# A change to a kernel

A Trainium2 kernel in raw Bass. Each change is traced through the code before it is run; then its result is given, and at the end why.

## The inputs

From the reference program:

~~~python
D_MODEL = 1024
BATCH = 1
SEQ = 512
DEPTH = 2
GRID_W = 64
CTX_LEN = 256
FOUR_GROUPS = 4
FOUR_GC = D_MODEL // 8
FOUR_WIDTH = FOUR_GROUPS * FOUR_GC
NA_HEADS = 8
NA_HEAD_DIM = D_MODEL // 16
NA_WIDTH = NA_HEADS * NA_HEAD_DIM
NA_WIN_ROWS = 8
NA_WIN_COLS = 16
POOL_SIZES = (2, 4, 8, 16)
POOL_GC = D_MODEL // len(POOL_SIZES)
MLP_HIDDEN = 4 * D_MODEL
N_MOD = 6
RMS_EPS = 1e-6
N_EVEN = (DEPTH + 1) // 2
N_ODD = DEPTH // 2
DEPTH_2 = 1
ATTN_HEAD_DIM = 64
ATTN_Q_HEADS = 16
ATTN_KV_HEADS = 2
ATTN_GROUP = ATTN_Q_HEADS // ATTN_KV_HEADS
ATTN_WIDTH = ATTN_Q_HEADS * ATTN_HEAD_DIM
ATTN_KV_WIDTH = ATTN_KV_HEADS * ATTN_HEAD_DIM
WINDOW = 128
ATTN_BLOCK = 128
HGRN_EXPAND = 128
HGRN_HEADS = D_MODEL // HGRN_EXPAND
HGRN_K = HGRN_EXPAND
HGRN_V = D_MODEL // HGRN_HEADS
HGRN_KEY_WIDTH = HGRN_HEADS * HGRN_K
HGRN_WIDTH = HGRN_HEADS * HGRN_V
CHUNK = 64
FFN_HIDDEN = -(-(8 * D_MODEL) // (3 * 256)) * 256
EPS = 1e-6
NEG_INF = -1e30
IN_WIDTH = sum(IN_SPLITS)
def setup_inputs(seed=0):
    out = dict(first_inputs(seed))
    for name, value in second_inputs(seed + 1).items():
        if name != "x":
            out[name + "_2"] = value
    return out
def setup_inputs(seed=0):
    import zlib
    import numpy as np
    out = dict(_drawn_inputs(seed))
    spreads = {}
    factors = {'norm1_g': 5.946,
     'q_norm_g': 8.0,
     'k_norm_g': 8.0,
     'rpb': 8.0,
     'norm_mix_g_2': 4.952,
     'b_in_2': 8.0,
     'attn_sinks_2': 58.927,
     'hgrn_lb_logits_2': 8.0,
     'hgrn_norm_g_2': 8.0,
     'norm_ffn_g_2': 3.247}
    for name, (base, spread) in spreads.items():
        noise = np.random.default_rng([zlib.crc32(name.encode()), seed]).standard_normal(out[name].shape)
        drawn = base * np.exp(spread * noise) if base else spread * noise
        out[name] = __import__('jax').numpy.asarray(drawn.astype(out[name].dtype))
    for name, factor in factors.items():
        out[name] = (out[name] * factor).astype(out[name].dtype)
    return out
~~~

## The kernel

This version passes the check below. Parts that the changes do not touch are left out, as marked.

~~~python
from contextlib import ExitStack
import numpy as np
import concourse.bass as bass
from concourse import mybir
F32 = mybir.dt.float32
F32R = mybir.dt.float32r
ALU = mybir.AluOpType
ACT = mybir.ActivationFunctionType
AX_X = mybir.AxisListType.X
P = 128
D = 1024
KC = D // P
S = 512
# ... lines 14 to 18 left out
KB = 1024
NH, DH = 8, 64
# ... lines 21 to 27 left out
PLAN = [("v", 2), ("k", 2), ("q", 2), ("f", 2), ("wout", 4), ("mlp0", 32), ("pool", 4), ("mlp1", 32),
        ("aq", 4), ("akv", 1), ("ga", 8), ("hgrn", 16), ("gb", 8), ("wout2", 4), ("ffn", 34)]
FIRST, _at = {}, 0
for _name, _n in PLAN:
    FIRST[_name] = _at
# ... lines 33 to 50 left out
def build_program(nc, t):
    es = ExitStack()
    with es:
# ... lines 54 to 56 left out
        def at(name, shape, dt, offset):
            return nc.alloc_sbuf_tensor_at(name, shape, dt, offset=base + offset)
# ... lines 59 to 67 left out
        A = o
# ... lines 69 to 105 left out
        ff = at("ff", [P, 2, 2, S // 2], F32, RAW0 + 24 * KB)
        sc = at("sc", [P, 3, 2, S], F32, A + 68 * KB)
        pT = at("pT", [P, 2, 2, S], F32, A + 80 * KB)
        sq = at("sq", [P, 2, S], F32, A + 80 * KB)
        tt = at("tt", [P, 2, S], F32, A + 84 * KB)
        ysb = at("ysb", [P, 2, 4, P], F32, RAW0 + 12 * KB)
        cw = at("cw", [P, FG, 2 * P], F32, RAW0 + 8 * KB)
        sqs0 = at("sqs0", [P, S], F32, A + 88 * KB)
        sqs1 = at("sqs1", [P, S], F32, A + 72 * KB)
        mask = at("mask", [P, 3, 256], F32, RAW0 + 28 * KB)
        csilb = at("csilb", [P, D], F32, A + 88 * KB)
        rrow = at("rrow", [P, 2, P], F32, A + 74 * KB)
        xrow = at("xrow", [P, 2, P], F32, A + 73 * KB)
        ah = at("ah", [P, KC, S], F32R, A)
        al = at("al", [P, KC, S], F32R, A + 16 * KB)
        mh = at("mh", [P, KC, S], F32R, A + 32 * KB)
        ml = at("ml", [P, KC, S], F32R, A + 48 * KB)
        rsb = at("rsb", [P, S], F32, A + 78 * KB)
        ccol = at("ccol", [P, 2], F32, A + 77 * KB)
        srow = at("srow", [P, BC], F32, A + 75 * KB)
        r1 = at("r1", [P, 2, S], F32, A + 64 * KB)
        v1 = at("v1", [P, 2, S], F32, A + 68 * KB)
        prow = at("prow", [P, FG, BC], F32, A + 88 * KB)
        band = at("band", [P, 3, FG, 144], F32, A)
        zt = at("zt", [P, FG, 4, BC], F32, A + 16 * KB)
        aqT = at("aqT", [P, KC, S], F32, A + 32 * KB)
        akT = at("akT", [P, S], F32, A + 48 * KB)
        av = at("av", [P, 4, P], F32, A + 50 * KB)
        wmask = at("wmask", [P, 2, 256], F32, A + 52 * KB)
# ... lines 135 to 141 stand in the diff
        yh = at("yh", [P, KC, S], F32, A + 32 * KB)
        hq = at("hq", [P, 2, S], F32, A)
        hk = at("hk", [P, 2, S], F32, A + 4 * KB)
        hv = at("hv", [P, 2, 4, 2 * P], F32, A + 8 * KB)
        hg = at("hg", [P, 2, S], F32, A + 86 * KB)
        ex = at("ex", [P, 4, S], F32, A + 16 * KB)
        lf = at("lf", [P, S], F32, A + 24 * KB)
        cum = at("cum", [P, S], F32, A + 26 * KB)
        krt = at("krt", [P, 4, P], F32, A + 28 * KB)
        qb = at("qb", [P, S], F32, A + 30 * KB)
        att = at("att", [P, S], F32, A + 48 * KB)
        st = at("st", [P, 8, P], F32, A + 50 * KB)
        rmask = at("rmask", [P, S], F32, A + 54 * KB)
        cmask = at("cmask", [P, S], mybir.dt.uint32, A + 56 * KB)
        bhrow = at("bhrow", [P, HG_HEADS, P], F32, A + 58 * KB)
        osq = at("osq", [P, S], F32, A + 62 * KB)
        ort = at("ort", [P, S], F32, A + 80 * KB)
        sgm = at("sgm", [P, S], F32, A + 82 * KB)
        onum = at("onum", [P, S], F32, A + 84 * KB)
        gq0 = at("gq0", [P, 2, S], F32, A + 58 * KB)
        gq2 = at("gq2", [P, 2, S], F32, A + 48 * KB)
        gq3 = at("gq3", [P, 2, S], F32, A + 54 * KB)
        gs = at("gs", [P, 2, S], F32, A + 32 * KB)
        gz = at("gz", [P, 2, S], F32, A + 36 * KB)
        fin = at("fin", [P, KC, S], F32, A + 40 * KB)
        bank = [nc.alloc_psum_tensor(f"bank{i}", [P, S], F32) for i in range(8)]
        raw_full = [sem(f"raw_full{i}") for i in range(RAW)]
        split_hi, split_lo = sem("split_hi"), sem("split_lo")
        bank_full = [sem(f"bank_full{i}") for i in range(4)]
# ... lines 171 to 196 left out
        pt_full, pt_copied, o_full, o_hi, o_lo = sem("pt_full"), sem("pt_copied"), sem("o_full"), sem("o_hi"), sem("o_lo")
        square_ready, a_hi, a_lo = sem("square_ready"), sem("a_hi"), sem("a_lo")
        prow_full, prow_ready = sem("prow_full"), sem("prow_ready")
        band_in, yp_full, yp_free = sem("band_in"), sem("yp_full"), sem("yp_free")
        b2_in, lb_ready = sem("b2_in"), sem("lb_ready")
        s2_full, smax2, sink_in, p2_exp, p2_recip, p2_norm = (
            sem("s2_full"), sem("smax2"), sem("sink_in"), sem("p2_exp"), sem("p2_recip"), sem("p2_norm"))
        pt2_full, pt2_copied, o2_full, o2_hi, o2_lo = sem("pt2_full"), sem("pt2_copied"), sem("o2_full"), sem("o2_hi"), sem("o2_lo")
        merged_ready, ga_open = sem("merged_ready"), sem("ga_open")
        GB_GATE = (gq0, sg, gq2, gq3)
        hg_in, att_zero = sem("hg_in"), sem("att_zero")
        q_sig, f_sig, k_done, f_lin, f_log = sem("q_sig"), sem("f_sig"), sem("k_done"), sem("f_lin"), sem("f_log")
        cum_ready, diff_ready, ex_done, qd_done, kd_done, qb_done, kr_done = (
            sem("cum_ready"), sem("diff_ready"), sem("ex_done"), sem("qd_done"), sem("kd_done"), sem("qb_done"), sem("kr_done"))
        krt_full, krt_copied, att_full, att_done, upd_full, st_done, oh_full = (
            sem("krt_full"), sem("krt_copied"), sem("att_full"), sem("att_done"), sem("upd_full"), sem("st_done"), sem("oh_full"))
        osq_ready, osum_full, oroot_ready, orstd_ready, on_ready, on_gated, yh_ready = (
            sem("osq_ready"), sem("osum_full"), sem("oroot_ready"), sem("orstd_ready"), sem("on_ready"), sem("on_gated"), sem("yh_ready"))
        y_hi, y_lo, m_hi, m_lo = sem("y_hi"), sem("y_lo"), sem("m_hi"), sem("m_lo")
        gs_ready, gz_ready, zv_ready, z_hi, z_lo, out_ready = (
            sem("gs_ready"), sem("gz_ready"), sem("zv_ready"), sem("z_hi"), sem("z_lo"), sem("out_ready"))
        out_done = sem("out_done")
        S_BANKS = (4, 5, 0)
        def s_bank(i, e):
            return bank[S_BANKS[(2 * i + e) % 3]]
        def table_of(i):
            return 3 * (i // 4) + (0, 1, 1, 2)[i % 4]
        def table_last(t):
# ... lines 225 to 232 stand in the diff
        ones_h = con[:, C_ONH:C_ONH + P]
        ones_v = con[:, C_ONV:C_ONV + P]
        sel = con[:, C_SEL:C_SEL + 2]
        one_col = con[:, C_ONE:C_ONE + 1]
        eps_col = con[:, C_EPS:C_EPS + 1]
        epsq_col = con[:, C_EPSQ:C_EPSQ + 1]
        def f32(x):
            return x.bitcast(F32)
        def mod(layer, j, k):
            return modc[:, 48 * layer + 8 * j + k:48 * layer + 8 * j + k + 1]
        def place(b, per=0):
            if chunks_of(b, per) == 2:
                return b % 2, 2 * ((b - FIRST["pool"]) // 2)
            return b % 2, 0
        def bank_of(b, half):
            return 2 * (b % 2) + half
        def used(b, q=0, per=0):
            return b // 2 + (per // 2) * q if per else b // 2
        def count(b, q=0, per=0):
            return b + per * q if per else b
        def lows(b, quarter=4, q=0, per=0):
            return 4 * b + quarter + 4 * per * q if per else 4 * b + quarter
        def chunks_of(b, per=0):
            return 2 if not per and FIRST["pool"] <= b < FIRST["pool"] + 4 else KC
        def wait_block(eng, b, q=0, per=0):
            eng.wait_ge(bank_full[bank_of(b, 1)], used(b, q, per) + 1)
        HN = [("k", 0), ("k", 1), ("kc", 0), ("k", 2), ("k", 3), ("q", 0), ("q", 1), ("q", 2), ("q", 3), ("kc", 1)]
        HN_AFTER = {(3, -1): 0, (3, 0): 1, (3, 1): 2, (4, 0): 3, (4, 1): 4, (5, 0): 5, (5, 1): 6, (6, 0): 7, (6, 1): 8, (7, 0): 9}
# ... lines 261 to 332 left out
        def _(sp):
# ... lines 334 to 424 left out
            for j in range(5):
                load(b0 + j, t["w_att2"][j])
                if j == 3:
                    wait_block(sp, b0)
                    sp.dma_start(wmask[:], t["wmask"]).then_inc(b2_in, 16)
                    sp.dma_start(bvrow[:], t["bvrow"]).then_inc(b2_in, 16)
            for j in range(8):
                load(FIRST["ga"] + j, t["w_ga"][j] if j < 4 else t["w_ba"][j - 4])
# ... lines 433 to 455 left out
        def _(act):
            def split(b, q=0, per=0, part=None):
                s = b % RAW
                nk = chunks_of(b, per)
                if part == 1:
                    act.activation(wh[:, b % 2, nk // 2:nk], raw[:, s, nk // 2:nk], ACT.Copy).then_inc(split_hi, 4)
                    return
                act.wait_ge(raw_full[s], 16 * (b // RAW + 1) + 16 * (per // RAW) * q if per else 16 * (b // RAW + 1))
                slot, c = place(b, per)
                if (per or b >= 2) and not c:
                    act.wait_ge(bank_full[bank_of(b, 1)], used(b, q, per))
                if 2 <= b < 4:
                    act.wait_ge(ctx_full, b - 1)
                if part == 0:
                    act.activation(wh[:, b % 2, 0:nk // 2], raw[:, s, 0:nk // 2], ACT.Copy)
                    return
                act.activation(wh[:, slot, c:c + nk], raw[:, s, 0:nk], ACT.Copy).then_inc(split_hi, 4)
            def squares(name, src, ks, n=S):
                i = NORM[name]
                for k in ks:
# ... lines 476 to 481 left out
            def plain_highs(name, ks):
                for k in ks:
# ... lines 484 to 487 left out
            def statistics(name, ks):
                for k in ks:
# ... lines 490 to 497 left out
            def highs(name, shift, hi, n=S):
                for k in range(KC):
                    if name in EARLY and k in (4, 5):
                        split(THIRD[name], part=k - 4)
                    act.wait_ge(t_ready, 8 * FULL[name] + k + 1)
                    if shift is None:
                        ins = act.activation(hi[:, k, :], tt[:, k % 2, 0:n], ACT.Copy)
# ... lines 505 to 515 left out
            def rows_out(u):
                act.wait_ge(rows_full, u + 1)
                act.activation(modrow[:, u % 2, :], bank[4 + u % 2][:, 0:2 * P], ACT.Copy).then_inc(rows_copied, 1)
            def squares_ctx(ks):
                for k in ks:
# ... lines 521 to 523 left out
            split(0)
            for k in range(KC):
                if k < KC - 1:
                    rows_out(k + 1)
                if k == 7:
                    split(1)
# ... lines 530 to 540 left out
            def hn_root(i):
# ... lines 542 to 544 left out
                if HN[i][0] == "q":
                    act.activation(tt[:, i % 2], bank[6][:], ACT.Sqrt, bias=epsq_col, scale=float(DH)).then_inc(hroot_ready, 1)
                else:
                    act.activation(tt[:, i % 2], bank[6][:], ACT.Sqrt, bias=eps_col).then_inc(hroot_ready, 1)
            for b in range(8):
                if b:
                    split(b + 1)
                if b in (1, 2):
                    act.wait_ge(ctx_full, b)
                    act.activation(vc[:, :, BC * (b - 1):BC * b], bank[3 + b][:].rearrange("p (a n) -> p a n", a=2), ACT.Copy).then_inc(ctx_free, 1)
# ... lines 555 to 557 left out
                for half in range(2):
# ... lines 559 to 565 left out
                    if b < 2:
                        act.wait_ge(bank_full[bi], used(b) + 1)
                        act.activation(vnat[:, 2 * half:2 * half + 2, BC * b:BC * b + BC],
                                       bank[bi][:].rearrange("p (a n) -> p a n", a=2), ACT.Copy).then_inc(bank_free[bi], 1)
                    if b >= 6:
# ... lines 571 to 573 left out
                        act.activation(fT[:, 2 * (b - 6) + half, :], bank[bi][:], ACT.Copy).then_inc(bank_free[bi], 1)
            def y_copy(g):
# ... lines 576 to 578 left out
                act.activation(ysb[:, g % 2], bank[1][:].rearrange("p (a n) -> p a n", a=4), ACT.Copy).then_inc(y_ready, 1)
            def sine_copy(g):
# ... lines 581 to 583 left out
                act.activation(sine[:], bank[1][:, DFT_SIN:S], ACT.Copy).then_inc(sine_ready, 1)
            def four_high(g):
                act.wait_ge(four_ready, g + 1)
                act.activation(uh[:, g, :], four[:], ACT.Copy).then_inc(four_hi, 1)
# ... lines 588 to 593 left out
            def copy_pt(i):
                if i >= 2:
                    act.wait_ge(o_full, i - 1)
                for e in range(2):
                    act.wait_ge(pt_full, 2 * i + e + 1)
                    act.activation(pT[:, i % 2, e, :], bank[6 + e][:], ACT.Copy).then_inc(pt_copied, 1)
            def o_high(hp):
                act.wait_ge(o_full, 4 * hp + 4)
                act.activation(uh[:, 4 + hp, :].rearrange("p (r w c) -> p w r c", r=ROWS, c=QC),
                               bank[2 + hp % 2][:].rearrange("p (w r c) -> p w r c", r=ROWS, c=QC), ACT.Copy).then_inc(o_hi, 1)
# ... lines 604 to 618 left out
            for b in range(8, 12):
                split(b + 1)
# ... lines 621 to 623 left out
            split(FIRST["mlp0"] + 1)
            statistics("mlp0", (7,))
            root("mlp0")
            def mlp(layer, after):
                b0 = FIRST[f"mlp{layer}"]
                def group(q, last=False, first=False):
                    for j in range(8):
                        for half in range(2 if j < 4 else 0):
                            bi, m = bank_of(b0 + j, half), 2 * j + half
                            if first and j == 0:
# ... lines 634 to 641 left out
                        if (not last or j < 7) and not (first and j == 0):
                            split(b0 + j + 2, q, 8)
                        if last and j >= 4:
                            if j < 7:
                                statistics(after, (2 * (j - 4), 2 * (j - 4) + 1))
                            else:
                                statistics(after, (6,))
                                split(b0 + 33)
                                statistics(after, (7,))
                group(0, first=True)
# ... lines 652 to 657 left out
            def shift_row(i):
                act.wait_ge(prow_full, i + 1)
                act.activation(prow[:, 2 * i:2 * i + 2, :], bank[4 + i][:].rearrange("p (a n) -> p a n", a=2), ACT.Copy).then_inc(prow_ready, 1)
            split(b0 + 2)
# ... lines 662 to 664 left out
            split(b0 + 3)
# ... lines 666 to 669 left out
            split(FIRST["mlp1"])
            for k in range(KC):
                if k == 2:
                    split(FIRST["mlp1"] + 1)
                pool_squares(k)
            root("mlp1")
            highs("mlp1", lambda k: mod(1, 3, k), uh)
            mlp(1, "mix2")
            root("mix2")
            highs("mix2", None, uh)
            act.wait_ge(lb_ready, 1)
            act.activation(lbs[:, 0, :], lbs[:, 0, :], ACT.Sigmoid).then_inc(lb_ready, 1)
            b0 = FIRST["aq"]
            for j in range(5):
                for half in range(2 if j < 4 else 1):
                    bi = bank_of(b0 + j, half)
                    out, col = (aqT[:, 2 * j + half, :], V_BQ + 2 * j + half) if j < 4 else (akT[:], V_BK)
                    if j == 0:
                        act.wait_ge(bank_free[bi], used(b0) + 1)
                        act.activation(out, tt[:, half], ACT.Identity, bias=vec[:, col:col + 1]).then_inc(first_done, 1)
                        continue
                    act.wait_ge(bank_full[bi], used(b0 + j) + 1)
                    act.activation(out, bank[bi][:], ACT.Identity, bias=vec[:, col:col + 1]).then_inc(bank_free[bi], 1)
                if j:
                    split(b0 + j + 2)
            def exp2(i):
                w = keys2(i % 4)
                act.wait_ge(sink_in, 3 * (i // 4) + min(i % 4, 2) + 1)
                if i >= 2:
                    act.wait_ge(pt2_full, i - 1)
                for e in range(2):
                    act.wait_ge(smax2, 2 * i + e + 1)
                    act.activation(pn2[:, i % 2, e, 0:w + 1], sc2[:, i % 2, e, 0:w + 1], ACT.Exp, scale=-1.0, bias=stat[:, 3 + 10 * (i % 2), e:e + 1],
# ... lines 703 to 724 stand in the diff
                for half in range(2):
                    m = 2 * j + half
                    act.wait_ge(bank_free[bank_of(FIRST["ga"] + 3, 1)], used(FIRST["ga"] + 3) + 1)
                    act.activation(merged[:, m, :], merged[:, m, :], ACT.Sigmoid).then_inc(ga_open, 1)
                if j < 3:
                    split(FIRST["ga"] + 6 + j)
            def gate_b(g):
                b = FIRST["gb"] + g
                for half in range(2):
                    bi, m = bank_of(b, half), 2 * g + half
                    act.wait_ge(bank_full[bi], used(b) + 1)
                    act.activation(GB_GATE[g][:, half], bank[bi][:], ACT.Sigmoid, bias=vec[:, V_BGB + m:V_BGB + m + 1]).then_inc(bank_free[bi], 1)
            def head_exps(n):
                act.wait_ge(diff_ready, 2 * n + 1)
                act.activation(ex[:, 1], ex[:, 0], ACT.Exp, scale=-1.0).then_inc(ex_done, 1)
                act.activation(ex[:, 0], ex[:, 0], ACT.Exp).then_inc(ex_done, 1)
                if n:
                    act.wait_ge(st_done, 7 * n)
                    act.wait_ge(qb_done, n)
                act.activation(ex[:, 2], cum[:], ACT.Exp).then_inc(ex_done, 1)
                act.wait_ge(diff_ready, 2 * n + 2)
                act.activation(ex[:, 3], ex[:, 3], ACT.Exp).then_inc(ex_done, 1)
            def head_gate(n):
                b, half = g_block(n), n % 2
                act.wait_ge(bank_full[bank_of(b, half)], used(b) + 1)
                if n >= 2:
                    act.wait_ge(yh_ready, n - 1)
                act.activation(hg[:, n % 2], bank[bank_of(b, half)][:], ACT.Sigmoid, bias=vec[:, V_BHG + n:V_BHG + n + 1]).then_inc(bank_free[bank_of(b, half)], 1)
# ... lines 753 to 758 left out
            def head_turned(n):
# ... lines 760 to 762 left out
                act.activation(krt[:].rearrange("p a n -> p (a n)"), bank[4][:], ACT.Copy).then_inc(krt_copied, 1)
# ... lines 764 to 787 left out
            for half in range(2):
                act.wait_ge(bank_free[bank_of(FIRST["ga"] + 7, half)], used(FIRST["ga"] + 7) + 1)
            for p in periods(1):
                if is_head(p - 2):
                    head_root(p - 2)
                split(qf_block(p) + 1)
# ... lines 794 to 804 left out
                split(qf_block(p) + 2)
# ... lines 806 to 813 left out
            for k in range(KC):
                if k == 3:
                    split(FIRST["gb"] + 3)
                act.wait_ge(yh_ready, k + 1)
                act.activation(ah[:, k, :], yh[:, k, :], ACT.Copy).then_inc(y_hi, 1)
            gate_b(1)
            for g in (2, 3):
                gate_b(g)
                split(FIRST["gb"] + 2 + g)
            for k in range(KC):
                if k % 2 == 0 and k < 6:
                    split(FIRST["gb"] + 6 + k // 2)
                act.wait_ge(merged_ready, k + 1)
                act.activation(uh[:, k, :], merged[:, k, :], ACT.Copy).then_inc(m_hi, 1)
            for j in range(4):
                split(FIRST["wout2"] + j + 1)
# ... lines 830 to 832 left out
            split(FIRST["ffn"] + 1)
# ... lines 834 to 845 left out
            for j in range(24):
                if j % 12 < 8 and j % 2 == 0:
                    gate_units(j, j - 4 * (j // 12))
                if j:
                    split(b0 + j + 2)
            for j in range(10):
                if j < 6 and j % 2 == 0:
                    gate_units(24 + j, 16 + j)
                if j < 8:
                    split(b0 + 24 + j + 2)
# ... lines 856 to 861 left out
        def _(pool):
            def split(b, q=0, per=0):
                pool.wait_ge(split_hi, lows(b, 4, q, per))
                nk = chunks_of(b, per)
                slot, c = place(b, per)
                for k in range(0, nk, 2):
                    pool.tensor_tensor(wl[:, slot, c + k:c + k + 2], raw[:, b % RAW, k:k + 2], f32(wh[:, slot, c + k:c + k + 2]), ALU.subtract).then_inc(split_lo, 8 // nk)
            def add_squares(name, ks, n=S):
                i, sqs = NORM[name], norm_sqs(name)
                for k in ks:
# ... lines 872 to 881 left out
            split(0)
            split(1)
# ... lines 884 to 907 left out
            for b in range(2, 8):
                split(b)
# ... lines 910 to 921 left out
            split(8)
# ... lines 923 to 929 left out
            for b in range(8, 12):
                split(b + 1)
# ... lines 932 to 934 left out
            def mlp(layer, after):
                def group(q, last=False):
                    for j in range(8):
                        split(FIRST[f"mlp{layer}"] + j + 1, q, 8)
# ... lines 939 to 945 left out
            for b in range(FIRST["pool"], FIRST["pool"] + 4):
                split(b + 1)
            mlp(1, "mix2")
            for b in range(FIRST["aq"], FIRST["hgrn"]):
                split(b + 1)
            with pool.Fori(0, 4) as q:
                for j in range(4):
                    split(FIRST["hgrn"] + j + 1, q, 4)
            for b in range(FIRST["gb"], FIRST["ffn"]):
                split(b + 1)
# ... lines 956 to 959 left out
            with pool.Fori(0, 2) as q:
                for j in range(12):
                    split(FIRST["ffn"] + j + 1, q, 12)
            for j in range(10):
                if j < 9:
                    split(FIRST["ffn"] + 24 + j + 1)
# ... lines 966 to 969 left out
        def _(pe):
            def passes(out, ah_, al_, bh, bl, first, last):
                pe.matmul(out, ah_, bh, start=first, stop=False)
# ... lines 973 to 994 left out
            def product_by_token(b, first=0, nk=KC, ready=None):
                c = place(b)[1]
                for half in range(2):
# ... lines 998 to 1000 left out
                    for a in range(2):
                        tok = slice(P * (2 * half + a), P * (2 * half + a) + P)
                        for k in range(nk):
                            if half == 0 and a == 0:
                                if ready:
                                    ready(first + k)
                                if k % 2 == 0:
                                    pe.wait_ge(split_lo, lows(b, k // 2 + 1 if nk == KC else 4))
                            last = passes(bank[bi][:, BC * a:BC * a + BC], uh[:, first + k, tok], ul[:, first + k, tok], wh[:, b % 2, c + k, :], wl[:, b % 2, c + k, :], k == 0, k == nk - 1)
# ... lines 1010 to 1013 left out
            def rows(out, src, first, last):
                for a in range(S // P):
                    ins = pe.matmul(out[32 * a:32 * a + 32, 0:P], ones_v[:, 0:32], src[:, P * a:P * a + P], start=first, stop=last, skip_group_check=True)
# ... lines 1017 to 1175 left out
            def fourier_y(g):
# ... lines 1177 to 1181 left out
                for part in range(2):
                    for a in range(2):
                        o = 2 * P * part + P * a
                        last = pe.matmul(bank[1][:, o:o + P], ff[:, g % 2, part, P * a:P * a + P], cw[:, g, P * part:P * part + P], start=True, stop=True)
                        if part and not a:
                            pe.matmul(bank[1][0:1, o:o + P], fT[:, g, 256:257], cw[:, g, 0:P], start=True, stop=True)
                last.then_inc(y_full, 1)
            def fourier_out(g, part):
                y, cosine = ysb[:, g % 2], bank[1][:, 0:DFT_SIN]
                if part == 0:
# ... lines 1192 to 1199 left out
            def fourier_step(i):
# ... lines 1201 to 1204 left out
                for part in range(2):
                    if i - 1 - part in Y_STEP:
                        fourier_out(Y_STEP[i - 1 - part], part)
# ... lines 1208 to 1278 left out
            def mlp(layer):
                b0, i = FIRST[f"mlp{layer}"], NORM[f"mlp{layer}"]
                def group(q, first=False):
                    for j in range(8):
                        if first and j == 0:
                            first_product(f"mlp{layer}", b0)
                        elif j < 4:
                            product(b0 + j, uh, ul, q, 8, ready=normed(f"mlp{layer}") if j == (1 if first else 0) else None)
# ... lines 1287 to 1303 left out
            def pool_product(g):
                product_by_token(b0 + g, first=2 * g, nk=2, ready=lambda k: pe.wait_ge(xlo_ready, 8 * PLAIN["pool"] + k + 1))
# ... lines 1306 to 1334 left out
            for m in range(2, KC):
                pool_band(m)
                if m == 5:
                    shift_columns(1)
            mlp(1)
            b0 = FIRST["aq"]
            first_product("mix2", b0)
            for j in range(1, 4):
                product(b0 + j, uh, ul, ready=normed("mix2") if j == 1 else None)
            def half_and_half(b, first_by_token, q=0, per=0):
                pe.wait_ge(split_lo, lows(b, 4, q, per))
                for half in range(2):
                    bi = bank_of(b, half)
                    w = slice(P * half, P * half + P)
                    pe.wait_ge(bank_free[bi], used(b, q, per))
                    if half == (0 if first_by_token else 1):
                        for a in range(4):
                            tok = slice(P * a, P * a + P)
                            for k in range(KC):
                                last = passes(bank[bi][:, P * a:P * a + P], uh[:, k, tok], ul[:, k, tok], wh[:, b % 2, k, w], wl[:, b % 2, k, w], k == 0, k == KC - 1)
                    else:
                        for k in range(KC):
                            last = passes(bank[bi][:], wh[:, b % 2, k, w], wl[:, b % 2, k, w], uh[:, k, :], ul[:, k, :], k == 0, k == KC - 1)
                    last.then_inc(bank_full[bi], 1)
            half_and_half(b0 + 4, False)
            def scores2(i):
                c, n = ITEMS2[i]
                if i == 0:
                    for b in range(b0, b0 + 5):
# ... lines 1364 to 1375 stand in the diff
                if i >= 1:
                    pe.wait_ge(pt2_copied, i)
                for e in range(2):
                    for a in range(keys2(ITEMS2[i][1]) // P):
                        last = pe.transpose(bank[6][:, 2 * P * e + P * a:2 * P * e + P * a + P], pn2[:, i % 2, e, P * a:P * a + P], ident)
                last.then_inc(pt2_full, 1)
            def values2(i):
                c, n = ITEMS2[i]
                if n == 0 and c >= 2:
                    pe.wait_ge(o2_lo, c - 1)
                pe.wait_ge(pt2_copied, i + 1)
# ... lines 1387 to 1393 stand in the diff
                b, half = FIRST["ga"] + g // 2, g % 2
                if i % 4 == 0:
                    pe.wait_ge(split_lo, lows(b))
                    if g:
                        pb = FIRST["ga"] + (g - 1) // 2
                        pe.wait_ge(bank_free[bank_of(pb, (g - 1) % 2)], used(pb) + 1)
                w = slice(P * half, P * half + P)
                for k in (2 * (i % 4), 2 * (i % 4) + 1):
# ... lines 1402 to 1419 stand in the diff
            def attend(n):
                pe.wait_ge(qd_done, n + 1)
                pe.wait_ge(kd_done, n + 1)
                pe.wait_ge(ex_done, 4 * n + 4)
                if n:
                    pe.wait_ge(on_ready, n)
                    pe.wait_ge(osq_ready, n)
                for a in range(4):
                    w = slice(P * a, P * a + P)
                    last = pe.matmul(bank[5][:, w], ex[:, 1, w], ex[:, 0, w], start=True, stop=True)
                last.then_inc(att_full, 1)
                pe.wait_ge(kr_done, n + 1)
                if n:
                    pe.wait_ge(oroot_ready, n)
                for a in range(4):
                    last = pe.transpose(bank[4][:, P * a:P * a + P], ex[:, 3, P * a:P * a + P], ident)
                last.then_inc(krt_full, 1)
            def updates(n):
                pe.wait_ge(krt_copied, n + 1)
                for half in range(2):
                    pe.wait_ge(bank_free[bank_of(v_block(n), half)], used(v_block(n)) + 1)
                for j in range(7):
                    r = slice(64 * (j % 2), 64 * (j % 2) + 64)
                    last = pe.matmul(bank[6 + j % 2][:, P * (j // 2):P * (j // 2) + P], krt[r, j // 2, :],
                                     hv[r, n // 2 % 2, j // 2, P * (n % 2):P * (n % 2) + P], start=True, stop=True)
                last.then_inc(upd_full, 1)
            def outputs(n):
                pe.wait_ge(att_done, n + 1)
                pe.wait_ge(qb_done, n + 1)
# ... lines 1449 to 1509 left out
        def _(dve):
# ... lines 1511 to 1555 left out
            def plain_lows(name, ks):
                hi, lo = plain(name)
                for k in ks:
# ... lines 1559 to 1571 left out
            def mod_dot(m, q=0, per=0, halves=(0, 1)):
                part, col = mod_part(m), mdot[:, m % 2]
                dve.wait_ge(mraw_full[m % 2], 16 * (m // 2 + 1) + 8 * per * q if per else 16 * (m // 2 + 1))
                for a in halves:
                    dve.tensor_tensor_reduce(part[:, a], part[:, a], csilb[:], 1.0, 0.0, ALU.mult, ALU.add, col[:, a:a + 1]).then_inc(mdot_done, 1)
# ... lines 1577 to 1692 left out
            def mlp(layer, after):
                b0, n0 = FIRST[f"mlp{layer}"], 32 * layer
                def group(q, last=False, first=False):
                    for j in range(8):
                        if first and j == 0:
                            first_scale(f"mlp{layer}", b0)
                        if first and layer == 0:
# ... lines 1700 to 1703 left out
                        if first and j == 4:
                            dve.wait_ge(mcol_ready, 16)
                        for half in range(2):
# ... lines 1707 to 1714 left out
                            if first and j == 0:
# ... lines 1716 to 1722 left out
                group(0, first=True)
# ... lines 1724 to 1758 left out
            pooled(1)
            plain_lows("mlp1", (0, 1))
            pool_out(3)
            pooled(2)
            dve.wait_ge(srow_full, 2)
            dve.tensor_copy(srow[:], bank[7][:, 0:BC]).then_inc(srow_ready, 1)
            for m in range(3, KC):
                pooled(m)
                plain_lows("mlp1", (m - 1,))
                if m == 6:
                    dve.wait_ge(ccol_full, 2)
                    dve.tensor_copy(ccol[:], bank[7][:, BC:BC + 2]).then_inc(ccol_ready, 1)
            plain_lows("mlp1", (KC - 1,))
            norm_factor("mlp1")
            norm("mlp1", h, lambda k: gm[:, 4, k:k + 1], lambda k: mod(1, 3, k), uh, ul)
            mlp(1, "mix2")
            dve.tensor_tensor(lbs[:, 0, :], vec[:, V_LB:V_LB + 8], vec[:, V_LB + 8:V_LB + 16], ALU.subtract).then_inc(lb_ready, 1)
            dve.tensor_scalar(lbs[:, 2, :], vec[:, V_BHF:V_BHF + 8], -1.0, None, ALU.mult).then_inc(lb_ready, 0 + 1)
            norm_factor("mix2")
            norm("mix2", h, lambda k: vec[:, V_MIX + k:V_MIX + k + 1], None, uh, ul)
            dve.wait_ge(lb_ready, 3)
            dve.tensor_scalar(lbs[:, 1, :], lbs[:, 0, :], -1.0, 1.0, ALU.mult, ALU.add).then_inc(lb_ready, 1)
            first_scale("mix2", FIRST["aq"])
            b = FIRST["aq"] + 4
            dve.wait_ge(b2_in, 32)
            dve.wait_ge(bank_full[bank_of(b, 1)], used(b) + 1)
            dve.tensor_tensor(av[:], bank[bank_of(b, 1)][:].rearrange("p (a n) -> p a n", a=4),
                              bvrow[:].rearrange("p (a n) -> p a n", a=1).to_broadcast([P, 4, P]), ALU.add).then_inc(bank_free[bank_of(b, 1)], 1)
            sinks = vec[:, V_SINK:V_SINK + 16].rearrange("p (e c) -> p c e", e=2)
            def row_max2(i):
                c, n = ITEMS2[i]
                dve.wait_ge(s2_full, i + 1)
                if i >= 2:
                    dve.wait_ge(p2_exp, 2 * (i - 1))
                w = keys2(n)
                if n < 3:
# ... lines 1795 to 1801 stand in the diff
                dve.reciprocal(stat[:, 9 + 10 * (i % 2), :], stat[:, 7 + 10 * (i % 2), :]).then_inc(p2_recip, 1)
                dve.wait_ge(p2_recip, i + 1)
                for e in range(2):
                    w = keys2(ITEMS2[i][1])
                    dve.tensor_scalar(pn2[:, i % 2, e, 0:w], pn2[:, i % 2, e, 0:w], stat[:, 9 + 10 * (i % 2), e:e + 1], None, ALU.mult).then_inc(p2_norm, 1)
            def o2_low(c):
                dve.wait_ge(o2_hi, c + 1)
                dve.tensor_tensor(al[:, c, :], bank[c % 2][:], f32(ah[:, c, :]), ALU.subtract).then_inc(o2_lo, 1)
            def gate_out(g):
# ... lines 1811 to 1826 stand in the diff
                    b, m = FIRST["ga"] + 4 + j, 2 * j + half
                    bi = bank_of(b, half)
                    dve.wait_ge(bank_full[bi], used(b) + 1)
                    dve.wait_ge(ga_open, m + 1)
                    dve.tensor_tensor(merged[:, m, :], bank[bi][:], merged[:, m, :], ALU.mult).then_inc(bank_free[bi], 1)
            def merged_low(k):
                dve.wait_ge(m_hi, k + 1)
                dve.tensor_tensor(ul[:, k, :], merged[:, k, :], f32(uh[:, k, :]), ALU.subtract).then_inc(m_lo, 1)
            def second_branch():
                for j in range(4):
                    for half in range(2):
                        b, m = FIRST["gb"] + 4 + j, 2 * j + half
                        bi = bank_of(b, half)
                        dve.wait_ge(bank_full[bi], used(b) + 1)
                        if half == 0:
                            dve.wait_ge(bank_free[bank_of(FIRST["gb"] + j, 1)], used(FIRST["gb"] + j) + 1)
                        if m >= 2:
                            dve.wait_ge(merged_ready, m - 1)
                        dve.tensor_tensor(mt[:, half], bank[bi][:], GB_GATE[j][:, half], ALU.mult).then_inc(bank_free[bi], 1)
                        dve.wait_ge(bank_free[bi], used(b) + 1)
                        dve.tensor_tensor(merged[:, m, :], merged[:, m, :], mt[:, half], ALU.add).then_inc(merged_ready, 1)
                        if m:
                            merged_low(m - 1)
                merged_low(KC - 1)
            def head_out(n):
                b = g_block(n)
                dve.wait_ge(on_ready, n + 1)
                dve.wait_ge(bank_free[bank_of(b, n % 2)], used(b) + 1)
                dve.tensor_tensor(onum[:], onum[:], hg[:, n % 2], ALU.mult).then_inc(on_gated, 1)
# ... lines 1856 to 2004 left out
def layout(i):
# ... lines 2006 to 2020 left out
    pairs = (np.arange(8)[:, None, None] + 8 * np.arange(2)[None, :, None]) * DH + np.arange(DH)
    pairs = pairs.reshape(-1)
    w, b = i["w_in_2"][0], i["b_in_2"][0]
    aq, akv, hq, hf, hi, hg, ga, gb = (slice(x, y) for x, y in zip((0, 1024, 1280, 2304, 3328, 4352, 5376, 6400), (1024, 1280, 2304, 3328, 4352, 5376, 6400, 7424)))
    t["vecs"] = np.concatenate([by_feature(x) for x in (
        i["norm1_g"], i["norm2_g"], np.tile(i["q_norm_g"][0], 2), np.tile(i["k_norm_g"][0], 2), i["norm_mix_g_2"], i["norm_ffn_g_2"],
        i["norm_final_g_2"], i["pool_scale"], i["hgrn_norm_g_2"], b[aq][pairs], b[1024:1152], b[ga], b[gb], b[hq], b[hf], b[hg],
# ... lines 2028 to 2031 left out
    t["w_ga"], t["w_gb"] = blocks(w[:, ga]), blocks(w[:, gb])
# ... lines 2033 to 2048 left out
    con[:64, C_ONH:C_ONH + 64] = con[64:, C_ONH + 64:C_ONH + 128] = 1 / DH
    con[:, C_ONE] = 1
    con[:, C_EPS] = EPS
    con[:, C_EPSQ] = EPS * DH
# ... lines 2053 to 2085 left out
    t["wmask"] = np.stack([np.where(k <= q, 0, 8 * NEG), np.where((k > q) & (k <= q + P), 0, 8 * NEG)], axis=1).astype(f)
# ... lines 2087 to 2101 left out
~~~

## The check

Each version is built for the chip and then run in the instruction-level simulator with its race detector on. The run must end, and the outputs must be finite and agree with the reference within bounds. A version can fail by a data race, a semaphore race, a deadlock, NaN or inf, wrong values, a read of memory that it has not written, or a refusal by the build. The simulator fills memory that was never written with NaN and refuses most reads of bytes that still belong to an earlier tile. The race detector takes semaphore waits and drains, with what follows from them, as order. Queue order serves between TensorE's matmuls and transposes, except in the row-tile case below; on another engine it does not order a compute instruction's write after an earlier compute instruction's read, whatever the distance. It also counts as data races, when nothing orders them, two engines on one PSUM bank and 32-partition quadrant, reads included; two matmuls from different row tiles of one tiling mode into one bank and quadrant; and two Pool instructions in which different Q7 cores both read or both write the same 16 partitions, the cores being counted from each operand's start partition. A wait on an engine's compute instruction covers its earlier compute instructions. Most reads of SBUF or PSUM bytes last written under another tensor's name are refused, padding included.

## Change 1, to the kernel above

~~~diff
--- before.py
+++ after.py
@@ -135,7 +135,7 @@
         bvrow = at("bvrow", [P, P], F32, A + 54 * KB)
         sc2 = at("sc2", [P, 2, 2, 260], F32, A + 55 * KB)
         pn2 = at("pn2", [P, 2, 2, 260], F32, A + 59 * KB + 256)
-        pT2 = at("pT2", [P, 2, S], F32, A + 80 * KB)
+        pT2 = at("pT2", [P, 4, S], F32, A + 80 * KB)
         merged = at("merged", [P, KC, S], F32, A + 64 * KB)
         sg = at("sg", [P, 2, S], F32, A + 80 * KB)
         mt = at("mt", [P, 2, S], F32, A + 84 * KB)
@@ -225,8 +225,10 @@
             return 4 * (t // 3) + (0, 2, 3)[t % 3]
         DOT_STEP = {2: (6, 0), 3: (6, 1), 6: (7, 0), 7: (7, 1), 10: (8, 0), 11: (8, 1), 14: (9, 0), 15: (9, 1)}
         Y_STEP = {1: 0, 5: 1, 9: 2, 13: 3}
-        S2_BANKS = [(4, 5), (2, 3)]
         ITEMS2 = [(c, n) for c in range(KC) for n in range(4)]
+        def s2_part(i, e):
+            n = i % 4
+            return bank[((4, 5), (2, 3))[n // 2][e]][:, 2 * P * (n % 2):2 * P * (n % 2) + keys2(n)]
         def keys2(n):
             return 2 * P if n else P
         ident = con[:, C_ID:C_ID + P]
@@ -703,22 +705,26 @@
                                    accum_out=stat[:, 7 + 10 * (i % 2), e:e + 1]).then_inc(p2_exp, 1)
             def copy_pt2(i):
                 act.wait_ge(pt2_full, i + 1)
-                if i >= 2:
-                    act.wait_ge(o2_full, i - 1)
+                if i >= 4:
+                    act.wait_ge(o2_full, i - 3)
                 w = keys2(ITEMS2[i][1])
-                act.activation(pT2[:, i % 2].rearrange("p (e n) -> p e n", e=2)[:, :, 0:w], bank[6][:].rearrange("p (e n) -> p e n", e=2)[:, :, 0:w], ACT.Copy).then_inc(pt2_copied, 1)
+                act.activation(pT2[:, i % 4].rearrange("p (e n) -> p e n", e=2)[:, :, 0:w], bank[6][:].rearrange("p (e n) -> p e n", e=2)[:, :, 0:w], ACT.Copy).then_inc(pt2_copied, 1)
             def o2_high(c):
                 act.wait_ge(o2_full, 4 * c + 4)
                 act.activation(ah[:, c, :], bank[c % 2][:], ACT.Copy).then_inc(o2_hi, 1)
-            for i in range(len(ITEMS2) + 2):
-                if i >= 2:
-                    copy_pt2(i - 2)
-                if i < len(ITEMS2):
-                    exp2(i)
-                if i >= 8 and i % 4 == 0:
-                    o2_high(i // 4 - 2)
-                if i >= 8 and i % 8 in (2, 3) and i < len(ITEMS2):
-                    split(FIRST["ga"] + 1 + i // 8, part=i % 8 - 2)
+            for c in range(KC):
+                exp2(4 * c)
+                exp2(4 * c + 1)
+                if c >= 2 and c % 2 == 0:
+                    split(FIRST["ga"] + 1 + c // 2)
+                if c:
+                    o2_high(c - 1)
+                copy_pt2(4 * c)
+                exp2(4 * c + 2)
+                copy_pt2(4 * c + 1)
+                exp2(4 * c + 3)
+                copy_pt2(4 * c + 2)
+                copy_pt2(4 * c + 3)
             o2_high(KC - 1)
             split(FIRST["ga"] + 5)
             for j in range(4):
@@ -1364,12 +1370,12 @@
                         for half in range(2):
                             pe.wait_ge(bank_free[bank_of(b, half)], used(b) + 1)
                     pe.wait_ge(first_done, 2 * EARLY["mix2"] + 2)
-                if i >= 2:
-                    pe.wait_ge(smax2, 2 * (i - 1))
+                if i >= 4:
+                    pe.wait_ge(smax2, 2 * (i - 3))
                 ks = P * max(0, n - 1)
                 for e in range(2):
                     r = slice(64 * e, 64 * e + 64)
-                    last = pe.matmul(bank[S2_BANKS[i % 2][e]][:, 0:keys2(n)], aqT[r, c, P * n:P * n + P], akT[r, ks:ks + keys2(n)], start=True, stop=True)
+                    last = pe.matmul(s2_part(i, e), aqT[r, c, P * n:P * n + P], akT[r, ks:ks + keys2(n)], start=True, stop=True)
                 last.then_inc(s2_full, 1)
             def turn2(i):
                 pe.wait_ge(p2_norm, 2 * (i + 1))
@@ -1387,7 +1393,7 @@
                 for e in range(2):
                     for a in range(keys2(n) // P):
                         last = pe.matmul(bank[c % 2][64 * e:64 * e + 64, P * n:P * n + P], av[:, max(0, n - 1) + a, 64 * e:64 * e + 64],
-                                         pT2[:, i % 2, P * (2 * e + a):P * (2 * e + a) + P], start=(a == 0), stop=(a == keys2(n) // P - 1))
+                                         pT2[:, n, P * (2 * e + a):P * (2 * e + a) + P], start=(a == 0), stop=(a == keys2(n) // P - 1))
                 last.then_inc(o2_full, 1)
             def gate_part(i):
                 g = i // 4
@@ -1402,18 +1408,17 @@
                     last = passes(bank[7][:], wh[:, b % 2, k, w], wl[:, b % 2, k, w], uh[:, k, :], ul[:, k, :], k == 0, k == KC - 1)
                 if i % 4 == 3:
                     last.then_inc(bank_full[bank_of(b, half)], 1)
-            def items2(first, n):
-                return [i for i in range(first, first + n) if 0 <= i < len(ITEMS2)]
-            for p in range(len(ITEMS2) // 2 + 2):
-                for i in items2(2 * p, 2):
-                    scores2(i)
-                for i in items2(2 * p - 4, 2):
-                    values2(i)
-                for e in range(2):
-                    for i in items2(2 * p + e, 1):
-                        gate_part(i)
-                    for i in items2(2 * p - 2 + e, 1):
-                        turn2(i)
+            for c in range(KC + 1):
+                if c < KC:
+                    for n in range(4):
+                        scores2(4 * c + n)
+                if c:
+                    for n in range(4):
+                        values2(4 * c - 4 + n)
+                if c < KC:
+                    for n in range(4):
+                        gate_part(4 * c + n)
+                        turn2(4 * c + n)
             pe.wait_ge(p2_norm, 2 * len(ITEMS2))
             for j in range(4, 8):
                 product(FIRST["ga"] + j, ah, al, ready=(lambda k: pe.wait_ge(o2_lo, k + 1)) if j == 4 else None)
@@ -1795,7 +1800,7 @@
                     dve.tensor_scalar(sc2[:, i % 2, :, w], sinks[:, c, :], -1.0, None, ALU.mult).then_inc(sink_in, 1)
                     dve.wait_ge(sink_in, 3 * c + n + 1)
                 for e in range(2):
-                    dve.tensor_tensor_reduce(sc2[:, i % 2, e, 0:w], bank[S2_BANKS[i % 2][e]][:, 0:w], wmask[:, min(n, 1), 0:w], -DH ** -0.5,
+                    dve.tensor_tensor_reduce(sc2[:, i % 2, e, 0:w], s2_part(i, e), wmask[:, min(n, 1), 0:w], -DH ** -0.5,
                                              sc2[:, i % 2, e, w:w + 1], ALU.add, ALU.min, stat[:, 3 + 10 * (i % 2), e:e + 1]).then_inc(smax2, 1)
             def total2(i):
                 dve.wait_ge(p2_exp, 2 * i + 2)
@@ -1811,16 +1816,20 @@
                 b, half = FIRST["ga"] + g // 2, g % 2
                 dve.wait_ge(bank_full[bank_of(b, half)], used(b) + 1)
                 dve.tensor_scalar(merged[:, g, :], bank[7][:], vec[:, V_BGA + g:V_BGA + g + 1], None, ALU.add).then_inc(bank_free[bank_of(b, half)], 1)
-            for i in range(len(ITEMS2) + 1):
-                if i >= 4 and i % 4 == 0:
-                    gate_out(i // 4 - 1)
-                if i < len(ITEMS2):
-                    row_max2(i)
-                if i >= 1:
-                    total2(i - 1)
-                if i >= 8 and i % 4 == 1:
-                    o2_low(i // 4 - 2)
-            o2_low(KC - 2)
+            for c in range(KC):
+                if c:
+                    gate_out(c - 1)
+                row_max2(4 * c)
+                row_max2(4 * c + 1)
+                total2(4 * c)
+                row_max2(4 * c + 2)
+                total2(4 * c + 1)
+                row_max2(4 * c + 3)
+                if c:
+                    o2_low(c - 1)
+                total2(4 * c + 2)
+                total2(4 * c + 3)
+            gate_out(KC - 1)
             o2_low(KC - 1)
             for j in range(4):
                 for half in range(2):
~~~

### Trace

1. The diff, hunk by hunk.
- `pT2` grows from [P,2,S] to [P,4,S] at A+80 KB.
- `S2_BANKS` is replaced by `s2_part(i, e)`: banks 4,5 for n=0,1 and banks 2,3 for n=2,3, column offset 256·(n%2).
- ScalarE `copy_pt2`: slot `i % 4`, guard `o2_full >= i - 3`; the loop is regrouped by c, and `split` is issued whole rather than by `part`.
- TensorE `scores2`: guard becomes `smax2 >= 2*(i-3)` for i>=4; output is `s2_part`.
- `values2` reads `pT2[:, n]`.
- The TensorE loop is regrouped: four scores, four values of c-1, then gate/turn pairs.
- VectorE `row_max2` reads `s2_part`.
- The VectorE loop is regrouped by c, ending with `gate_out(KC-1)` and `o2_low(KC-1)`.

2. Does the larger `pT2` overwrite live data? It spans 4·512·4 = 8192 bytes, A+80 to A+88 KB. Of `merged` (A+64 to A+80 KB) it touches nothing. The new half covers `tt` (A+84 to A+88 KB), `mt`, `onum` and part of `hg`. ScalarE reads `tt[:, half]` at j=0 with `then_inc(first_done, 1)`. `scores2(0)` waits on `first_done`, and every `copy_pt2` follows through `pt2_full`. `mt`, `onum` and `hg` are written after the attention phase. Other users of `tt` are in lines left out. The printed reads are covered.

3. Which banks does each item use? With `keys2` 128 for n=0 and 256 otherwise:
- i=0: banks 4,5, columns 0:128.
- i=1: banks 4,5, columns 256:512.
- i=2: banks 2,3, columns 0:256.
- i=3: banks 2,3, columns 256:512.
- i=4: banks 4,5, columns 0:128 again.

Every range lies inside 512 columns. Each matmul has `start=True, stop=True`, so clearing the bank's written-bits harms no open sum. The row tiles e=0 and e=1 go to different banks. Before the change, neighbours i and i+1 used different bank pairs; now items 0 and 1 share banks 4 and 5, and items 2 and 3 share banks 2 and 3.

4. Is the TensorE write of item 1 ordered against the VectorE read of item 0? The lines are:
- TensorE `scores2(0)` ends with `last.then_inc(s2_full, 1)`, so `s2_full` becomes 1.
- TensorE then issues `scores2(1)`. The `i == 0` block is skipped and `if i >= 4` is false, so no wait precedes its matmuls into bank 4 and bank 5, columns 256:512, 128 partitions.
- VectorE `row_max2(0)` waits `dve.wait_ge(s2_full, i + 1)`, which is 1, then the sink step, then `tensor_tensor_reduce` reads `s2_part(0, 0)`, bank 4 columns 0:128, and `s2_part(0, 1)`, bank 5.

The wait value 1 covers only the matmuls of item 0. Nothing makes VectorE wait for `s2_full >= 2` before that read, and nothing makes TensorE wait for `smax2 >= 2` before item 1. The `p2_exp` wait applies from i=2, and `sink_in` is incremented by VectorE itself. The columns are disjoint, but the Trainium skill, "PSUM — Partial Sum Buffer", states that two engines on one bank and quadrant collide even at different addresses, and the check counts such a pair as a data race. All four quadrants of banks 4 and 5 are shared. The pair is unordered on every schedule, on the first trip.

5. Does the pattern recur? `row_max2(2)` waits `s2_full >= 3` and `p2_exp >= 2`. Those exponentials depend on `smax2` and `sink_in` only, so `scores2(3)` into banks 2,3 is unordered against this read. At c=1, `scores2(4)` waits `smax2 >= 2`, weaker than the read of item 1 in the same bank (`smax2` 4). That gap is closed by `turn2(3)`, issued earlier on TensorE, which waits `p2_norm >= 8` and so follows `row_max2(3)`. `row_max2(4)` waits `s2_full >= 5`, while `scores2(5)` waits `smax2 >= 4`, already met, and writes banks 4,5 again. At c=7, items 28/29 and 30/31 behave alike. Two unordered pairs arise per c.

6. Does c=0 deadlock? TensorE issues four scores without further waits.
- VectorE: `row_max2(0)`, `row_max2(1)` give `smax2` 4; ScalarE `exp2(0)`, `exp2(1)` give `p2_exp` 4.
- `total2(0)` gives `p2_norm` 2; `turn2(0)` gives `pt2_full` 1; `copy_pt2(0)` gives `pt2_copied` 1.
- `row_max2(2)` needs `p2_exp` 2; `exp2(2)` needs `sink_in` 3, `pt2_full` 1, `smax2` 5 and 6.
- `total2(1)` gives `p2_norm` 4; `turn2(1)` runs; `copy_pt2(1)` follows.
- `row_max2(3)` needs `p2_exp` 4; `exp2(3)` needs `pt2_full` 2; `total2(2)`, `total2(3)` and turns 2, 3 follow.

The trip completes with `pt2_copied` 4 and `bank_full` raised by `gate_part(3)`.

7. Middle and last trips. At c=1 VectorE starts with `gate_out(0)`, met by `gate_part(3)`. `values2(0..3)` need `pt2_copied` 1 to 4 and give `o2_full` 4. `o2_high(0)` waits 4; `copy_pt2(4)` waits `o2_full >= 1`, the reader of slot 0. At c=2, `values2(4)` has item c=1 and takes no `o2_lo` wait. At c=3, `values2(8)` waits `o2_lo >= 1`, given by `o2_low(0)` in VectorE's c=1 trip; bank 0 is then free. At the end `values2(28..31)` gives `o2_full` 32, the value `o2_high(7)` needs. Counts: eight `gate_out`, eight `o2_low`, eight `o2_high`. No cycle appears.

8. The whole splits. They run at c=2,4,6 for blocks ga+2, ga+3, ga+4, the same three as the old i//8 = 1,2,3, each adding 4 to `split_hi`. With ga=97, `split(99)` waits `bank_full[3] >= 49`, raised by `gate_part(7)` (block 98 is ga+1; block 97 half 1 is g=1, bank index 3), issued in TensorE's c=1 trip. `gate_part(16)` needs block 99 only at c=4. `split(101)` at c=6 waits for block 99 half 1, g=5, finished at c=5. Each split thus precedes its use and follows the slot's last reader.

9. Weighing. The slot guards of `pT2`, the splits and the counts hold, and no deadlock was traced. The fault of step 4 is certain and comes at the first two items: TensorE's matmuls of `scores2(1)` and VectorE's reads in `row_max2(0)` share banks 4 and 5 with no wait between them. The change touches nothing earlier in the run, and values should be unaffected by it in simulation. The forecast is a data race reported as a PSUM bank conflict.

Verdict before the run: it fails with a data race (chance of passing: 3 in 100).

### Result

The version failed with a data race.

~~~text
PsumBankConflict: PSUM bank conflict (core 0): DVE READ(bank4) and the earlier PE WRITE(bank4) both use PSUM bank 4, partitions 0-31, and nothing orders them: the earlier instruction is PE instruction #5018 and engine DVE is only synchronized with PE instructions through #5017.
Prior Instruction I-7848 :  PE Matmult out=[dt.float32@bank4_set+256:[[512, 128], [1, 256]]] in=[dt.float32@akT_118_set:[[512, 64], [1, 256]], dt.float32@aqT_117_set+128:[[4096, 64], [1, 128]]] start_tensor_calc=True stop_tensor_calc=True tile_size=(64, 128) tile_position=(0, 0) 
Current Instruction I-13994 : DVE TENSOR_TENSOR_REDUCE_ADD_MIN wait:S[sink_in]>=1 out=[dt.float32@sc2_122_set:[[1040, 128], [1, 128]], dt.float32@stat_65_set+6:[[40, 128], [1, 1]]] in=[dt.float32@bank4_set:[[512, 128], [1, 128]], dt.float32@wmask_120_set:[[512, 128], [1, 128]], dt.float32@sc2_122_set+128:[[1040, 128], [1, 1]], -0.125] isa_opcode=174 verify=True op_name=TENSOR_TENSOR_REDUCE_ADD_MIN rd1_en=True subdim=0 shape=CustomDveShape.TTSS imm2=0.0 row=2 perf_max=0 stateful=False 
~~~

## Trying a fix

Step 4 found this: DVE's bank4 read is `row_max2(0)`, columns 0:128; PE #5018, at bank4+256, belongs to `scores2(1)`, one past the synchronized #5017. Each read must wait for its pair's second item. Step 5's recurrence at items 2 and 3 takes the same line.

~~~diff
--- before.py
+++ after.py
@@ -1793,5 +1793,5 @@
             def row_max2(i):
                 c, n = ITEMS2[i]
-                dve.wait_ge(s2_full, i + 1)
+                dve.wait_ge(s2_full, i - i % 2 + 2)
                 if i >= 2:
                     dve.wait_ge(p2_exp, 2 * (i - 1))
~~~

Items 0 and 1 now wait for `s2_full` 2, items 2 and 3 for 4, so both writers of a bank pair precede its reads. TensorE issues four scores in a row, whose guards rest only on the previous trip, so no cycle arises. The next trip's writes follow `turn2` of the last item, whose `p2_norm` wait covers all four `row_max2`. Left-out users of the bytes under the larger `pT2` are the remaining risk. Chance of passing: 87 in 100.

The patched version passed the check.

The run confirms that the race was the program's only reported fault, and it bears out the left-out uses of the bytes under `pT2` in the simulator; the patched version was not run on a chip. The patch cures it, giving up the overlap of a pair's first read with its second item's matmuls. Another place is `scores2`: let odd items wait for `smax2 >= 2 * i`, which puts the write after the read; this was not run.

## Why change 1 failed

The rule that decides is from the Trainium skill, "PSUM — Partial Sum Buffer": two engines may not access one bank and quadrant at once, even at disjoint columns. Before the change, `S2_BANKS[i % 2]` kept neighbouring items in different banks, and `smax2 >= 2 * (i - 1)` guarded reuse, so a wait for one item's scores was enough.

On a chip, an overlap in time raises `PSUM_COLLISION` and can corrupt the scores read.

The trace in hindsight. Step 4 decided it, naming the pair that the message reports. Step 8's value of ga, the block numbers taken from it and the count 49 are false: the `PLAN` entries before "ga" sum to 85, not 97 (2+2+2+2+4+32+4+32+4+1). The split at c=2 is therefore `split(87)` and waits `bank_full[3] >= 43`, and the split at c=6 is `split(89)`. The step's conclusion holds, since 85 is also odd: block ga half 1 is g=1 with bank index 3, and `gate_part(7)` raises that count in the c=1 trip. Step 2 rested partly on left-out users of `tt`; the patched version passes with the same `pT2`, loops and splits, which bears out the conclusions of steps 2 and 6 to 8 in the simulator. It also passes with the `smax2` guard of `scores2` unchanged, as step 5's argument from `turn2(3)` holds.

To carry over. When a change packs two matmul outputs into one PSUM bank at different columns, check that the reader's wait covers every write to that bank and quadrant that TensorE can issue before the read ends, not only the write of the columns being read.
